# A change to a kernel

A Trainium2 kernel in raw Bass. Each change is traced through the code before it is run; then its result is given, and at the end why.

## The inputs

From the reference program:

~~~python
D_MODEL = 1024
BATCH = 1
SEQ = 256
DEPTH = 2
CHUNK = 64
N_MIXERS = 2
N_ATTN_LAYERS = (DEPTH + 1) // 2
N_REC_LAYERS = DEPTH // 2
N_HEADS = 16
HEAD_DIM = D_MODEL // N_HEADS
LEFT_CHUNKS = 8
BAND_CHUNKS = LEFT_CHUNKS + 1
BAND = BAND_CHUNKS * CHUNK
MAX_REL_DIST = 128
N_REL = 2 * MAX_REL_DIST + 1
NEG_INF = -1e30
D_RNN = D_MODEL
N_RG_BLOCKS = 8
RG_BLOCK = D_RNN // N_RG_BLOCKS
CONV_WIDTH = 4
RG_C = 8.0
D_FF = 4 * D_MODEL
RMS_EPS = 1e-6
N_A = DEPTH // 2
N_B = DEPTH - N_A
PLE_DIM = 256
RWKV_HEAD = 64
RWKV_HEADS = D_MODEL // RWKV_HEAD
DECAY_LORA = 64
ICLR_LORA = 64
GN_EPS = 64e-5
DIFF_HEAD = 64
DIFF_HEADS = D_MODEL // (2 * DIFF_HEAD)
ROPE_DIMS = DIFF_HEAD // 4
ROPE_THETA = 500000.0
Q_BLOCK = 128
NORM_EPS = 1e-6
SUBLN_EPS = 1e-5
_drawn_inputs = setup_inputs
def setup_inputs(seed=0):
    out = dict(first_inputs(seed))
    for name, value in second_inputs(seed + 1).items():
        if name != "x":
            out[name + "_2"] = value
    return out
def setup_inputs(seed=0):
    import zlib
    import numpy as np
    out = dict(_drawn_inputs(seed))
    spreads = {}
    factors = {'rec_b_ga': 8.0,
     'rec_b_gx': 8.0,
     'norm_post_2': 3.445,
     'a_lnx_g_2': 4.387,
     'a_lnx_b_2': 3.594,
     'kv_norm_2': 4.99,
     'b_subln_2': 6.981,
     'ple_norm_2': 3.707}
    for name, (base, spread) in spreads.items():
        noise = np.random.default_rng([zlib.crc32(name.encode()), seed]).standard_normal(out[name].shape)
        drawn = base * np.exp(spread * noise) if base else spread * noise
        out[name] = jnp.asarray(drawn.astype(out[name].dtype))
    for name, factor in factors.items():
        out[name] = (out[name] * factor).astype(out[name].dtype)
    return out
~~~

## The kernel

This version passes the check below. Parts that the changes do not touch are left out, as marked.

~~~python
from contextlib import ExitStack
import numpy as np
import concourse.bass as bass
from concourse import mybir
ALU = mybir.AluOpType
ACT = mybir.ActivationFunctionType
F32 = mybir.dt.float32
F32R = mybir.dt.float32r
AX = mybir.AxisListType
P = 128
SEQ, D = 256, 1024
NT, KT = SEQ // P, D // P
# ... lines 13 to 19 left out
REC = ["x0", "x1", "x2", "x3", "x4", "x5", "g0", "x6", "x7", "g1", "y0", "y1", "g2", "g3", "y2", "y3", "y4", "y5", "y6", "y7"]
# ... lines 21 to 27 left out
for _m in range(4 * W_TILES):
    SPLITS.append(SPLITS[-1] + (_m not in PLAIN_PIECES))
# ... lines 30 to 67 left out
def build(nc, x, w, cols, rows, consts, relt, lora1, lora2, pT, lam, out):
    with ExitStack() as ctx:
# ... lines 70 to 84 left out
        psum = ctx.enter_context(nc.psum_tensor("psum", [P, 8, HALF], F32))
# ... lines 86 to 117 left out
        S = 2048
# ... lines 119 to 139 left out
        for _i in range(T_H8 + 1):
            for _b in range(4):
                bank_ = 4 + _b if _i in SPLIT_T or _i == T_N5 else 3 if _i in (T_K, T_QB) else 6 + _b % 2
                BANK_OF.append(bank_)
                PREVIOUS.append(_last.get(bank_))
                _last[bank_] = len(BANK_OF) - 1
                ACT_BANKS.append(ACT_BANKS[-1] + (_i in SPLIT_T or _b % 2 == 0))
                DVE_BANKS.append(DVE_BANKS[-1] + (_i in SPLIT_T or _b % 2 == 1))
# ... lines 148 to 152 left out
        def hold_clock(bank, n, square=None):
# ... lines 154 to 272 left out
        state_filled, state_ready, ys_filled, y_sq, y_var, y_root, y_ready, bv_ready, y_cent = (
            sem(n) for n in ("state_filled", "state_ready", "ys_filled", "y_sq", "y_var", "y_root", "y_ready",
                             "bv_ready", "y_cent"))
# ... lines 276 to 340 left out
        def pe_piece_of_tile(pe, n, i, bank, lhs, t):
            m = 4 * n + i
            tt = slice(t * P, (t + 1) * P)
            for j in range(2):
                k = 2 * i + j
                pairs = parts([x_[:, k, tt] for x_ in lhs], (high(m, 2, HALF)[:, j, :], low(m, 2, HALF)[:, j, :]))
                for q, (a, b) in enumerate(pairs):
                    ins = nc.tensor.matmul(psum[:, bank + t, :], a, b, start=(k == 0 and q == 0), stop=(k == KT - 1 and q == 2))
            return ins
        def pe_chunk(pe, n, c, lhs, banks_free, ready=None):
            for i in range(4):
                piece_ready(pe, 4 * n + i)
                if ready is not None:
                    ready(i)
                if i == 0 and banks_free is not None:
                    banks_free(pe, c)
                pe_piece(pe, n, i, 2 * (c % 2), lhs)
        def pe_linear(pe, first, chunks, lhs, banks_free=None, ready=None):
            for c in range(chunks):
                pe_chunk(pe, first + c, c, lhs, banks_free, ready if c == 0 else None)
        def pe_feature_tile(pe, m, out, ready=None):
            piece_ready(pe, m)
            for k in range(KT):
                if ready is not None and k % 2 == 0:
                    ready(k // 2)
                for q, (a, b) in enumerate(parts((high(m, KT, P)[:, k, :], low(m, KT, P)[:, k, :]), [x_[:, k, :] for x_ in xT2])):
                    ins = nc.tensor.matmul(out, a, b, start=(k == 0 and q == 0), stop=(k == KT - 1 and q == 2))
            ins.then_inc(piece_used, 1)
        xn = view(0, NT, D)
        xb = view(2 * S, KT, SEQ + 3)
        yg, xc, rg, ig, aa, th, bb_, hs = (view(i * S, KT, SEQ) for i in (4, 5, 6, 7, 8, 9, 0, 1))
        og = xc
        sp8, nsp8, cb = little(KT), little(KT), little(KT)
        spt = [little(KT) for _ in range(5)]
        half_ga, half_gx = little(KT), little(KT)
        vN, kap, bet, kN = (view(i * S, NT, D) for i in (0, 1, 2, 3))
        Pd, Pi, Pp, aN, rN = (view(i * S, NT, D) for i in (4, 5, 6, 7, 8))
        gN, tmp1, tmp2, sg = view(S, NT, D), view(0, NT, D), view(10 * S, NT, D), view(11 * S, NT, D)
        yN = rN
        KR = view(4 * S, KT, 2, SEQ)
        bT, khT = view(6 * S, KT, SEQ), view(7 * S, KT, SEQ)
        xTs = view(XT, KT, SEQ + 1)
        dT = view(14 * S, KT, SEQ)
        xm = [view(13 * S, KT, SEQ), view(12 * S, KT, SEQ)]
        xn5 = view(4 * S, NT, D)
        lora2_sb = view(8 * S, 2, D)
        lora1_sb = view(9 * S, 2, KT, 64)
        lt = view(10 * S, 2, SEQ)
        WORK = 23040
        MN = view(10 * S, KT, 5, 64)
        M_OF, N_OF = {1: 3, 2: 0}, {0: 1, 1: 4, 2: 2}
        GR = 8
        U = [view(WORK + 4096 * b, GR, 5, HD) for b in range(2)]
        OFF = [view(WORK + 4096 * b + 2560, 2, GR, HD) for b in range(2)]
        WU = [view(WORK + 4096 * b + 2560, GR, P) for b in range(2)]
        XX = [view(WORK + 4096 * b + 3584, GR, HD) for b in range(2)]
        HF = KT // 2
        Sg = [[None] + [view(at + 256 * g, HF, 64) for g in range(3)] for at in (WORK + 8192, WORK)]
        stmp = [view(at + 768, HF, 64) for at in (WORK + 8192, WORK)]
        STATE_BANK, YS_BANKS = [3, 4], [(3, 7), (5, 6)]
        xg = view(9 * S, KT, SEQ)
        bonus_v = row[:, 0:2, :]
        bon = little(32).rearrange("p (t h) -> p t h", t=NT)
        pc = little(32).rearrange("p (f g) -> p f g", f=KT)
        nrm = [[little(16).rearrange("p (t h) -> p t h", t=NT) for _ in range(2)] for _ in range(2)]
        mu_y, vr_y, rt_y, rs_y = (little(32).rearrange("p (t h) -> p t h", t=NT) for _ in range(4))
        ge = view(5 * S, NT, D)
        pss = [little(4).rearrange("p (c t) -> p c t", c=2) for _ in range(4)]
        posted = view(6 * S, NT, D)
        pT_sb = view(7 * S, 2, SEQ)
        MIXES = ["k", "w", "a", "r", "g", "v"]
        MU = {"r": 0, "k": 1, "v": 2, "g": 3, "w": 4, "a": 5}
        mixture = {"k": xm[0], "w": view(4 * S, KT, SEQ), "a": view(5 * S, KT, SEQ), "v": xm[0], "r": xm[1], "g": xg}
        hg = view(7 * S, NT, D)
        tss = [little(4).rearrange("p (c t) -> p c t", c=2) for _ in range(3)]
        def of_tile(a, i, n, t):
            return a[:, 2 * i:2 * i + 2 * n].rearrange("p (i t) -> p i t", t=NT)[:, :, t]
        def part_added(m, t, c):
            return (h_ready, 2 * m + 2) if (t, c) == (1, 1) else (h_tile0, 3 * m + 2 * t + c + 1)
        DVE_AT = {s_: i for i, s_ in enumerate(["x0", "x1", 1, 2, 3, 4, 5, 6, 7, 8, 9, 10, 11])}
# ... lines 421 to 430 stand in the diff
            eng.wait_ge(sems[b], pp * len(table) + table[step] + 1)
        kD, vD, qD, gD = (view(i * S, NT, D) for i in (0, 1, 2, 3))
        kDT, qDT, oD, oD2 = view(4 * S, KT, SEQ), view(5 * S, KT, SEQ), view(6 * S, NT, D), view(7 * S, NT, D)
        rt = [view(8 * S + 128 * i, NT, 8, 8) for i in range(4)]
        sd = view(9 * S, 4, 384)
        pt2 = view(8 * S + 1024, 2, 384)
        lamb = view(9 * S + 1536, 4, 64)
        lamp = view(9 * S + 1792, 2, 64)
        lams, lame, nlam = little(2), little(2), little(1)
        KVQG = [(kD, 0), (qD, 0), (vD, 0), (kD, 1), (qD, 1), (vD, 1), (gD, 0), (gD, 1)]
        KVQG_BANK = [0, 2, 0, 2, 0, 0, 0, 0]
        KVQG_X = [xTb2, xT2, xTb2, xTb2, xT2, xTb2, xT2, xT2]
        FILL2 = [2, 1, 1, 2, 2, 2, 1, 1, 1, 1, 1, 1, 1, 1, 1, 1]
        FILLED2 = [sum(FILL2[:hh]) for hh in range(HEADS + 1)]
        TILE_AT2 = {2: 3, 4: 4, 7: 5, 11: 6, 15: 7}
        PAIR_AT2 = {5: (0, 0, 2), 6: (1, 0, 3), 7: (2, 1, 2), 8: (3, 1, 3)}
        PV_AT2 = {2 * g + 5 + (g >= 4): g for g in range(8)}
        LAM0 = 0.8 - 0.6 * float(np.exp(-0.3))
        rd = [little(4).rearrange("p (c t) -> p c t", c=2) for _ in range(2)]
        def mlp_order():
            yield 1, 0
            for c in range(1, 8):
                yield 1, c
                yield 2, c - 1
            yield 2, 7
        def w1_piece(m, c, f):
            return 4 * ((W_MLP0, W_MLP1)[m] + list(mlp_order()).index((1, c))) + f
        def w2_piece(m, c, f):
            return 4 * ((W_MLP0, W_MLP1)[m] + list(mlp_order()).index((2, c))) + f
        def project_act(act, c):
            dst, half = QKV[c]
            used(act, W_QKV + c)
            nc.scalar.activation(dst[:, 0, half * HALF:(half + 1) * HALF], psum[:, QKV_BANK[c], :], ACT.Copy,
                                 scale=rstd[:, 0:1]).then_inc(qkv_act, 1)
        def project_dve(dve, c):
            dst, half = QKV[c]
            used(dve, W_QKV + c)
            nc.vector.tensor_scalar(dst[:, 1, half * HALF:(half + 1) * HALF], psum[:, QKV_BANK[c] + 1, :],
                                    rstd[:, 1:2], None, ALU.mult).then_inc(qkv_dve, 1)
        def attention_act(act, split_until):
            for hh in range(HEADS + 1):
                split_until(4 * W_QKV + 12 + FILLED[min(hh, 8)] + (7 if hh < 8 else 8))
                if hh < HEADS:
                    act.wait_ge(mx_ready, hh + 1)
                    buf = sbuf_s[:, hh % 3, :]
                    nc.scalar.activation(buf[:, 0:256], buf[:, 0:256], ACT.Exp, bias=nmx[:, hh, 1:2],
                                         accum_out=sums[:, hh, 1:2])
                    nc.scalar.activation(buf[:, 256:384], buf[:, 256:384], ACT.Exp, bias=nmx[:, hh, 0:1],
                                         accum_out=sums[:, hh, 0:1]).then_inc(exp_done, 1)
                if hh + 1 in PAIR_AT and PAIR_AT[hh + 1][0] % 2 == 0:
                    i, which, b = PAIR_AT[hh + 1]
                    evacuate_pair(act, T_K, i, (qT, kT)[which], b)
                if hh + 1 in TILE_AT:
                    project_act(act, TILE_AT[hh + 1])
                if hh >= 1:
                    g = hh - 1
                    act.wait_ge(pt_filled, g + 1)
                    if g >= 2:
                        act.wait_ge(pv_done, g - 1)
                    nc.scalar.copy(sbuf_pt[:, g % 2, :], psum[:, 6 + g % 2, 0:384]).then_inc(pt_copied, 1)
        def mlp_act(act, m, split_until):
            for c in range(8):
                for b in range(2):
                    split_until(w1_piece(m, c, 2 * b + 1) + 1 + AHEAD)
                    used_piece(act, w1_piece(m, c, 2 * b + 1))
                    if c >= 1:
                        act.wait_ge(z_low, 16 * m + 2 * (c - 1) + b + 1)
                    u = slice(2 * b, 2 * b + 2)
                    nc.scalar.activation(zr[:, u, :], psum[:, 4 + 2 * (c % 2) + b, :], ACT.Relu).then_inc(z_relu, 1)
                    act.wait_ge(z_relu, 16 * m + 2 * c + b + 1)
                    if c >= 2:
                        used_piece(act, w2_piece(m, c - 2, 3))
                    nc.scalar.activation(zh[:, c % 2, u, :], zr[:, u, :], ACT.Square).then_inc(z_high, 1)
            split_until(min(w2_piece(m, 7, 0) + RING, 4 * W_RKVG))
        def head_outputs(dve, settle, g):
            dve.wait_ge(exp_done, 4 * g + 4)
            settle(nc.vector.reciprocal(rsum[:, 4 * g:4 * g + 4, :], sums[:, 4 * g:4 * g + 4, :]))
            dve.wait_ge(pv_done, 4 * g + 4)
            dst = on[:, :, 4 * g * HD:(4 * g + 4) * HD].rearrange("p t (h d) -> p h t d", d=HD)
            src = psum[:, O_BANK[g], :].rearrange("p (h t d) -> p h t d", t=NT, d=HD)
# ... lines 511 to 599 left out
        def _(pool):
# ... lines 601 to 655 left out
            for pp in range(GROUPS):
                for b in range(2):
                    core_wait(pool, core_dve, DVE_AT, pp, b, "x1")
                    nc.gpsimd.tensor_tensor(U[b][:, :, 0, :], U[b][:, :, 1, :], C("eye2").unsqueeze(1).broadcast_to([P, GR, HD]),
                                            ALU.add).then_inc(core_pool[b], 1)
                if pp == 0:
# ... lines 662 to 684 left out
            def rope(i):
# ... lines 686 to 689 left out
                x1, x2 = v[:, :, :, 0:8], v[:, :, :, 8:16]
                for d, s0, s1 in ((0, x1, cosb), (1, x2, sinb), (2, x2, cosb), (3, x1, sinb)):
                    ins = nc.gpsimd.tensor_tensor(rt[d], s0, s1, ALU.mult)
                pool_settle(ins)
                nc.gpsimd.tensor_tensor(x1, rt[0], rt[1], ALU.subtract)
# ... lines 695 to 719 left out
        def _(act):
# ... lines 721 to 806 left out
            split_until(REC_AT["x0"] + RING)
# ... lines 808 to 919 left out
            for pp in range(GROUPS):
                for s_, b in ORDER:
                    if s_ not in ACT_AT:
                        continue
                    if pp == 1 and s_ == 11 and b == 0:
                        y_square(0)
                        y_deviation(0)
                    f0, B = 4 * pp + 2 * b, 4 * b
                    core_wait(act, core_filled, PE_AT, pp, b, s_)
                    eight = lambda k: psum[:, B + k, :].rearrange("p (q n) -> p q n", q=GR)
                    if s_ == 2:
                        act.wait_ge(core_pool[b], pp + 1)
# ... lines 932 to 949 left out
                    if pp == 1 and b == 1 and s_ in (2, 4, 6, 8):
# ... lines 951 to 1094 left out
        def _(dve):
# ... lines 1096 to 1398 left out
            for pp in range(GROUPS):
                for s_, b in ORDER:
                    f0, B = 4 * pp + 2 * b, 4 * b
                    if pp == 1 and b == 1 and s_ == 1:
                        first_state(0)
                    if pp == 1 and b == 0:
# ... lines 1405 to 1411 left out
                    core_wait(dve, core_filled, PE_AT, pp, b, s_)
# ... lines 1413 to 1429 left out
                    elif s_ == 3:
                        dve.wait_ge(core_pool[b], pp + 1)
# ... lines 1432 to 1608 left out
        def _(pe):
# ... lines 1610 to 1804 left out
            def state_step(half, g):
                pe.wait_ge(state_ready, 3 * half + g)
                for f in range(HF):
                    for p0 in (0, HD):
                        n = 256 * (g - 1) + 64 * f
                        ins = nc.tensor.matmul(psum[p0:p0 + HD, STATE_BANK[half], n:n + 64], MN[p0:p0 + HD, half * HF + f, M_OF[g], :],
                                               Sg[half][g][p0:p0 + HD, f, :], start=True, stop=True)
                ins.then_inc(state_filled, 1)
# ... lines 1813 to 1824 left out
            for pp in range(GROUPS):
                for s_, b in ORDER:
                    f0, B = 4 * pp + 2 * b, 4 * b
                    dve_did = lambda st, p_=pp: core_wait(pe, core_dve, DVE_AT, p_, b, st)
                    act_did = lambda st, p_=pp: core_wait(pe, core_act, ACT_AT, p_, b, st)
# ... lines 1830 to 1846 left out
                    if isinstance(s_, str):
                        fi = int(s_[1])
                        f = f0 + fi
                        if fi == 0 and pp > 0:
                            dve_did(11, pp - 1)
                            act_did(11, pp - 1)
                        for t in range(NT):
                            for k, left in enumerate((bT, khT)):
                                for hh, c in CORNERS:
                                    hr = here[hh]
                                    ins = nc.tensor.matmul(psum[here[c], B + 2 * hh + fi, 256 * t + P * k:256 * t + P * k + P],
                                                           left[hr, f, tok(t, c)], KR[hr, f, :, tok(t, c)], start=True, stop=True)
                    elif s_ == 1:
                        dve_did("x0")
                        for fi in range(2):
                            for t in range(NT):
                                for hh, c in CORNERS:
                                    n = HD * (2 * fi + t)
                                    ins = nc.tensor.matmul(psum[here[c], B + 2 * hh, n:n + HD], KR[here[hh], f0 + fi, 0, tok(t, c)],
                                                           bT[here[hh], f0 + fi, tok(t, c)], start=True, stop=True)
                    elif s_ == 2:
                        dve_did(1)
                        both(1, X_, U1)
                        both(2, U1, X_)
                        ins = both(3, lambda fi, hh, t, q, c: u[here[c], q, 3, :], V_)
                    elif s_ == 3:
                        dve_did(2)
                        act_did(2)
                        pe.wait_ge(core_pool[b], pp + 1)
                        both(0, X_, Z_)
                        both(1, X_, U1)
                        ins = both(2, U1, X_)
                    elif s_ == 4:
                        dve_did(3)
                        act_did(3)
                        both(3, X_, Z_)
                        ins = both(2, U1, X_)
                    elif s_ == 5:
                        dve_did(4)
                        act_did(4)
                        ins = both(0, X_, Z_)
                    elif s_ in (6, 8):
                        dve_did(s_ - 1)
                        both(1, Z_, lambda fi, hh, t, q, c: C("eye2")[here[c], :])
                        ins = both(2, lambda fi, hh, t, q, c: o_[here[c], (s_ - 6) // 2, q, :], Z_)
                    elif s_ in (7, 9):
                        dve_did(s_ - 1)
                        act_did(s_ - 1)
                        ins = both(0, X_, U1)
                    elif s_ == 10:
                        dve_did(9)
                        for fi, hh, t, q in many:
                            for w_, rhs in enumerate((lambda c: kap[here[c], t, head(fi, hh)], lambda c: u[here[c], q, 3, :])):
                                for c in range(2):
                                    n = P * (q % 4) + HD * w_
                                    ins = nc.tensor.matmul(psum[here[c], B + 1 + q // 4, n:n + HD], z_(q, c), rhs(c),
                                                           start=True, stop=True)
                    else:
                        act_did(10)
                        dve_did(10)
                        if pp == 1:
                            pe.wait_ge(ys_taken, 2)
                        for fi in range(2):
                            f = f0 + fi
                            for t in range(NT):
                                for c in range(2):
                                    g = 2 * t + c
                                    for hh in range(2):
                                        w_, hd = wu[here[c], slot(fi, hh, t), :], head(fi, hh)
                                        at = lambda n: psum[here[hh], B + 2 + c, (P if c else 192) * fi + 64 * (n - 3 * c):
                                                            (P if c else 192) * fi + 64 * (n - 3 * c) + 64]
                                        if g in (1, 2):
                                            o = at(M_OF[g])
                                            nc.tensor.matmul(o, C("eye2")[here[c], :], C("eye2")[here[c], :], start=True, stop=False)
                                            nc.tensor.matmul(o, w_[:, 0:64], bet[here[c], t, hd], start=False, stop=True)
                                        if g < 3:
                                            o = at(N_OF[g])
                                            nc.tensor.matmul(o, kN[here[c], t, hd], vN[here[c], t, hd], start=True, stop=False)
                                            nc.tensor.matmul(o, bet[here[c], t, hd], w_[:, 64:128], start=False, stop=True)
                                for hh, c in CORNERS:
                                    q = slot(fi, hh, t)
                                    n = (256 if c else 0) + P * fi + HD * t
                                    nc.tensor.matmul(psum[here[hh], B + 1 + 2 * c, n:n + HD], wu[here[c], q, 0:64], u[here[c], q, 2, :],
                                                     start=True, stop=True)
                                for hh in range(2):
                                    q = slot(fi, hh, t)
                                    for c in range(2):
                                        o = psum[here[c], B, 256 * t + HD * (2 * fi + hh):256 * t + HD * (2 * fi + hh) + HD]
                                        nc.tensor.matmul(o, u[here[c], q, 4, :], vN[here[c], t, head(fi, hh)], start=True, stop=False)
                                        ins = nc.tensor.matmul(o, u[here[c], q, 2, :], wu[here[c], q, 64:128], start=False, stop=True)
                    ins.then_inc(core_filled[b], 1)
                    if pp == 1 and b == 1 and s_ in (4, 5):
                        state_step(0, s_ - 3)
                    if pp == 1 and b == 1 and s_ == 6:
                        state_outputs(0)
            def core_done(b):
                core_wait(pe, core_dve, DVE_AT, GROUPS - 1, b, 11)
                core_wait(pe, core_act, ACT_AT, GROUPS - 1, b, 11)
            def gate_piece(j, i):
                if j == 0:
                    mixed("g")(i)
                piece_ready(pe, 4 * (W_RKVG + 6 + j) + i)
                if (j, i) != (0, 0):
                    pe.wait_ge(xg_low, i + 1)
                pe_piece(pe, W_RKVG + 6 + j, i, 2 * j, xTb2 if (j, i) != (0, 0) else xg)
            core_done(0)
            gate_piece(0, 0)
            core_done(1)
            state_step(1, 1)
            gate_piece(0, 1)
            state_step(1, 2)
            gate_piece(0, 2)
            state_outputs(1)
            for n in range(3, 7):
                gate_piece(n // 4, n % 4)
            pe.wait_ge(y_ready, 1)
            pe_transposes(pe, T_YA, yN, blocks=(0, 1))
            gate_piece(1, 3)
            def embed_pe(tile, e_n, T):
                pe.wait_ge(lor_landed, 48 + 16 * e_n)
                hold_clock(4, 3)
                pe.wait_ge(part_sq, 8 * e_n + 4)
                pe.wait_ge(part_gain, 4 * e_n + 4)
                for k in range(2):
                    m = 4 * tile + k
                    piece_ready(pe, m)
                    piece_ready(pe, m + 2)
                    for c in range(2):
                        for t in range(NT):
                            ins = nc.tensor.matmul(psum[:, 2 * c + t, :], pT_sb[:, k, t * P:(t + 1) * P],
                                                   raw(m)[:, c * HALF:(c + 1) * HALF], start=(k == 0), stop=(k == 1))
                    ins.then_inc(piece_used, 2 * k + 1)
                pe_transposes(pe, T, h, h_halves(pe, 6 + e_n))
                for i in range(4):
                    piece_ready(pe, 4 * (tile + 1) + i)
                    for t in range(NT):
                        bank_out(pe, 4 * T + max(i, t))
                        ins = pe_piece_of_tile(pe, tile + 1, i, 4, xT2, t)
                    ins.then_inc(piece_used, 1)
                for t in range(NT):
                    for i in range(4):
                        piece_ready(pe, 4 * (tile + 2) + i)
                        ins = pe_piece_of_tile(pe, tile + 2, i, 6, xT2, t)
                        if t == 1:
                            ins.then_inc(piece_used, 1)
                    if t == 0:
                        ins.then_inc(gate_pass, 1)
            def out_piece(first, T, i):
                piece_ready(pe, 4 * first + i)
                transposed(pe, T)(i)
                pe_piece(pe, first, i, 0, xT2)
            out_piece(W_OUT_A, T_YA, 0)
            pe.wait_ge(y_ready, 2)
            pe_transposes(pe, T_YA, yN, blocks=(2, 3))
            for i in (1, 2, 3):
                out_piece(W_OUT_A, T_YA, i)
            pe_chunk(pe, W_OUT_A + 1, 1, xT2, None)
            embed_pe(W_PLE0, 0, T_H6)
            def token_ready(t):
                def ready(b):
                    pe.wait_ge(h_token, 2 * t + b // 2 + 1)
                    if t == 0:
                        pe.wait_ge(gate_act, max(1, b))
                return ready
            pe.wait_ge(ge_ready, 1)
            hold_clock(0, 8)
            pe_transposes_of_tile(pe, T_H7, h, 0, token_ready(0))
            hold_clock(0, 14)
            pe_transposes_of_tile(pe, T_H7, h, 1, token_ready(1))
            def kvqg_out(n):
                pe.wait_ge(kv_act, n)
                pe.wait_ge(kv_dve, min(n, 6))
            def kvqg_piece(c, i):
                piece_ready(pe, 4 * (W_KVQG + c) + i)
                pe_piece(pe, W_KVQG + c, i, KVQG_BANK[c], KVQG_X[c])
            for c in range(2):
                for i in range(4):
# ... lines 2024 to 2096 left out
def layout(inp):
    f = lambda n: np.ascontiguousarray(np.asarray(inp[n]))
    tiles = []
    def cols_tile(wm, c):
        tiles.append(wm[:, c * HALF:(c + 1) * HALF].reshape(KT, P, HALF).transpose(1, 0, 2).reshape(P, 4096))
    def rows_tile(wm, c):
        tiles.append(wm[c * HALF:(c + 1) * HALF].reshape(4, P, D).transpose(1, 0, 2).reshape(P, 4096))
    def feature_tiles(wm, c):
        tiles.append(wm[:, c * HALF:(c + 1) * HALF].reshape(KT, P, 4, P).transpose(1, 2, 0, 3).reshape(P, 4096))
# ... lines 2106 to 2112 left out
    def ple(i):
        half = f("ple_w_2")[i].reshape(2, P, D).transpose(1, 0, 2).reshape(P, 2048)
        tiles.append(np.concatenate([half, half], 1))
# ... lines 2116 to 2130 left out
    both = np.stack([gates, gates], 1).transpose(4, 0, 1, 2, 3, 5).reshape(P, 4096)
    rec |= {f"g{i}": both[:, i * PIECE:(i + 1) * PIECE] for i in range(4)}
    for n in range(5):
        tiles.append(np.concatenate([rec[name] for name in REC[4 * n:4 * n + 4]], 1))
# ... lines 2135 to 2186 left out
~~~

## The check

Each version is built for the chip and then run in the instruction-level simulator with its race detector on. The run must end, and the outputs must be finite and agree with the reference within bounds. A version can fail by a data race, a semaphore race, a deadlock, NaN or inf, wrong values, a read of memory that it has not written, or a refusal by the build. The simulator fills memory that was never written with NaN and refuses most reads of bytes that still belong to an earlier tile.

## Change 1, to the kernel above

~~~diff
--- before.py
+++ after.py
@@ -421,10 +421,8 @@
         ACT_AT = {s_: i for i, s_ in enumerate([2, 3, 4, 6, 8, 10, 11])}
         PE_AT = {s_: i for i, s_ in enumerate(["x0", "x1"] + list(range(1, 12)))}
         GROUPS = 2
-        ORDER = [("x0", 0), ("x1", 0), (1, 0), ("x0", 1), ("x1", 1)]
-        for _s in range(2, 12):
-            ORDER += [(_s, 0), (_s - 1, 1)]
-        ORDER.append((11, 1))
+        ORDER = [(_s, _b) for _b in range(2) for _s in ("x0", "x1", 1)]
+        ORDER += [(_s, _b) for _s in range(2, 12) for _b in range(2)]
         def slot(fi, hh, t):
             return 4 * hh + 2 * fi + t
         def core_wait(eng, sems, table, pp, b, step):
~~~

### Trace

1. Inventory. There is one hunk, which rebuilds `ORDER`.
   - Old list: (x0,0),(x1,0),(1,0),(x0,1),(x1,1), then (2,0),(1,1),(3,0),(2,1) … (11,0),(10,1),(11,1).
   - New list: (x0,0),(x1,0),(1,0),(x0,1),(x1,1),(1,1), then (2,0),(2,1),(3,0),(3,1) … (11,0),(11,1).
   - Both have 26 entries. The PE, ACT and DVE loops all use it. It touches PSUM banks 0–3 (b=0) and 4–7 (b=1), `core_filled`, `core_dve`, `core_act`, and every side job placed by `pp`, `b`, `s_`. No shape or name changes.

2. Do the counts still match? `core_wait` waits for `pp * len(table) + table[step] + 1` on a semaphore of one b. With PE_AT of 13 entries, step 4 of b=1 in pp=1 is 13+5+1 = 19. Inside one b the new order is still x0, x1, 1, 2 … 11, so the increments reach the same values at the same steps. Count closed.

3. Can the main chain hang by itself? PE at (2,0) waits for DVE step 1 of b=0. DVE reaches it after PE's (1,0), which is earlier in the list. PE's (2,1) needs DVE (1,1), again earlier. PE, ACT and DVE walk the same list and each wait names an earlier step of the same b. At the start of pp=1, `dve_did(11, pp - 1)` and `act_did(11, pp - 1)` name finished entries. The chain has no cycle.

4. Pool: it waits for DVE x1 of b=0, then x1 of b=1, and increments `core_pool[b]`. PE at step 3, ACT at step 2 and DVE at step 3 wait for pp+1. DVE still performs x1 of b=1 before (2,0). These waits can be met.

5. Which side jobs lean on the interleaving? PE has `if pp == 1 and b == 1 and s_ in (4, 5): state_step(0, s_ - 3)`. `state_step(0, 1)` writes `psum[p0:p0 + HD, STATE_BANK[half], n:n + 64]` with STATE_BANK[0] = 3, n = 0, 64, 128, 192, on both halves of the partitions. Bank 3 belongs to b=0 (B = 0, B+3).

6. Who else holds bank 3 at that time? At s_=4, PE runs `both(3, X_, Z_)`. The body of `both` is left out, but its first argument pairs with `eight = lambda k: psum[:, B + k, :]`, so for b=0 it fills bank 3. ACT_AT and DVE_AT both contain 4. PE's step 5 starts with `dve_did(4)` and `act_did(4)`, the waits for the consumers of that step.

7. Old run, pp=1: (4,0) fills bank 3; (3,1); (5,0) waits for DVE and ACT step 4 of b=0; (4,1); `state_step(0,1)` writes bank 3. The overwrite was closed by the waits in (5,0).

8. New run, pp=1: (4,0) fills bank 3; (4,1) waits only for `dve_did(3)` and `act_did(3)` of b=1; then `state_step(0,1)` runs; (5,0) comes afterwards. The b=1 step-3 waits imply that the consumers passed (3,1), which precedes (4,0) in their lists. They say nothing about the reads of (4,0).

9. Does `state_ready` close it? `state_step(0,1)` waits for value 3*0+1 = 1. DVE calls `first_state(0)` on reaching (1,1) in pp=1, before (4,0). Its body is left out, but the name and place make it the supplier of the first value. That value precedes the step-4 reads, so it orders nothing after them. The state matmul itself contains no other wait.

10. What results? PE can write columns 0–255 of bank 3 while step 4's product there is unread or being read. The Trainium skill's PSUM page calls a TensorE write beside a VectorE or ScalarE read in one bank and quadrant a collision. PE's own queue order does not protect the reader on another engine.

11. Second call: `state_step(0,2)` follows (5,1) and writes columns 256–511; (5,0) has waited by then, so bank 3 is free of the step-4 readers. Its `state_ready` value 2 comes from a DVE hook under `pp == 1 and b == 0`, whose lines are left out. If that hook sat after (6,0), a cycle with PE would arise; the printed lines do not show it.

12. `state_outputs(0)` follows (6,1). If it uses banks 3 and 7, the step-4 data of both groups has been consumed through the step-5 waits. `ys_taken` at step 11 has hidden suppliers and stays undecided.

13. Weighing: the lost order between the step-4 readers of bank 3 and `state_step(0,1)` is met first, ahead of any possible trouble at the second state step. Stale or wrong numbers would only follow from it. The forecast is a data race on PSUM bank 3.

Verdict before the run: it fails with a data race (chance of passing: 9 in 100).

### Result

The version failed with a data race.

~~~text
PsumBankConflict: PSUM bank conflict (core 0): PE WRITE(psum) and the earlier DVE READ(psum) both use PSUM bank 3, partitions 0-31, and nothing orders them: the earlier instruction is DVE instruction #448 and engine PE is only synchronized with DVE instructions through #447.
Prior Instruction I-3954 : DVE TensorTensor wait:S[core_filled0]>=19 out=[dt.float32@arena_set+23040:[[32800, 128], [320, 8], [1, 64]]] in=[dt.float32@psum_set+1536:[[4096, 128], [1, 512]], dt.float32@arena_set+23040:[[32800, 128], [320, 8], [1, 64]]] op=AluOpType.add  update:S[core_dve0]++1
Current Instruction I-9932 :  PE Matmult wait:S[state_ready]>=1 out=[dt.float32@psum_set+1536:[[4096, 64], [1, 64]]] in=[dt.float32@arena_set+31232:[[32800, 64], [1, 64]], dt.float32@arena_set+20672:[[32800, 64], [1, 64]]] start_tensor_calc=True stop_tensor_calc=True tile_size=(64, 64) tile_position=(0, 0) 
~~~

## Trying a fix

Steps 8 to 10 found it. The earlier access is DVE instruction #448, which waits for `core_filled0` >= 19 (13+5+1: step 4, b=0, pp=1) and reads bank 3. The later one is PE's `state_step(0, 1)`, holding `state_ready` >= 1; PE knows DVE only through #447. The repair must put the state work behind (5,0).

~~~diff
--- before.py
+++ after.py
@@ -1934,7 +1934,7 @@
                                         ins = nc.tensor.matmul(o, u[here[c], q, 2, :], wu[here[c], q, 64:128], start=False, stop=True)
                     ins.then_inc(core_filled[b], 1)
-                    if pp == 1 and b == 1 and s_ in (4, 5):
-                        state_step(0, s_ - 3)
-                    if pp == 1 and b == 1 and s_ == 6:
+                    if pp == 1 and b == 1 and s_ in (5, 6):
+                        state_step(0, s_ - 4)
+                    if pp == 1 and b == 1 and s_ == 7:
                         state_outputs(0)
             def core_done(b):
~~~

`state_step(0, 1)` now follows (5,0), whose `dve_did(4)` and `act_did(4)` cover the readers of bank 3. The second step and `state_outputs(0)` again follow (6,0) and (7,0), as before the change, and all precede step 11, the next core use of bank 3. Counts stay. The risk is a left-out ACT or DVE hook that needs the state work before b=1 steps 5 to 7; likely the DVE hooks stand late enough, so a pass is favoured. Chance of passing: 77 in 100.

The patched version passed the check.

The run confirms the moved placement in the simulator; the patched version was not run on a chip. The patch cures the fault, because PE waits for the step-4 readers of bank 3 before `state_step(0, 1)`. It gives up the earlier slot: each piece of state work now stands behind one more b=1 step. The new `ORDER` stays. The sentence that the repair must put the state work behind (5,0) is too strict: the fault asks only that `state_step(0, 1)` come after a wait on PE that covers the step-4 readers of bank 3, and such a wait placed directly before it would order the write too. Moving the second state step and `state_outputs(0)` was not tested alone, and the forecast's remark on DVE hooks guessed at left-out lines.

## Why change 1 failed

The deciding rule comes from the message and is backed by the Trainium skill's PSUM page: a TensorE write and a VectorE read in one bank and quadrant must be ordered. Before the change, `dve_did(4)` and `act_did(4)` in (5,0) did this.

On a chip (not run) an overlap raises a collision error and the reader can get wrong data; a write that comes first destroys unread products. A chip would be exposed to harm too.

The trace in hindsight. Step 8 decided it, with step 7 giving the lost protection.

Step 3 says that each wait names an earlier step of the same b. That does not hold for ACT and DVE: their `core_wait` on `core_filled` names PE's fill of the same step, as the message's wait for `core_filled0` >= 19 at step 4 shows. The chain still has no cycle, because PE's waits in a step name only earlier steps of DVE and ACT.

Step 6 inferred from the unprinted `both` and the `eight` lambda that bank 3 holds step 4's product; the message confirms the DVE read of that bank. Step 9 inferred the supplier of `state_ready` from the name `first_state`; the message confirms only that the value 1 did not order the read.

Step 11 states as a fact that a DVE hook under `pp == 1 and b == 0` gives the second `state_ready` value; the lines of that hook are not printed. Steps 11 and 12 left the meeting of that value and of `ys_taken` open. The pass of the patched version shows that both are met in the simulator with the later placement; for the failing placement they stay open, since its run stopped at the first state step.

To carry over. When a shared step order is changed, check each side job placed by step number that writes memory which another step's readers use, such as a PSUM bank of the other group: find the wait that covered the last readers and see whether it, or another wait that covers them, still comes before the job on the writing engine.
